# A change to a kernel

A Trainium2 kernel in raw Bass. Each change is traced through the code before it is run; then its result is given, and at the end why.

## The inputs

From the reference program:

~~~python
D_MODEL = 1024
BATCH = 1
SEQ = 512
DEPTH = 1
CHUNK = 64
MIX_WIDTH = D_MODEL
POOL_WIDTH = MIX_WIDTH // 2
POOL_WINDOWS = (2, 4, 8, 16)
POOL_GROUPS = len(POOL_WINDOWS)
POOL_GROUP_DIM = POOL_WIDTH // POOL_GROUPS
ATTN_WIDTH = MIX_WIDTH - POOL_WIDTH
HEAD_DIM = 64
N_Q_HEADS = ATTN_WIDTH // HEAD_DIM
N_KV_HEADS = 2
GQA_GROUP = N_Q_HEADS // N_KV_HEADS
KV_WIDTH = N_KV_HEADS * HEAD_DIM
WINDOW = 128
WINDOW_CHUNKS = max(1, int(round(WINDOW / CHUNK)))
IN_WIDTH = POOL_WIDTH + ATTN_WIDTH + 2 * KV_WIDTH
PEER_HEADS = 8
PEER_NKEYS = 128
PEER_EXPERTS = PEER_NKEYS * PEER_NKEYS
PEER_TOPK = 16
PEER_QDIM = 256
PEER_HALF = PEER_QDIM // 2
PEER_TOKEN_BLOCK = 128
PLE_DIM = 256
LN_EPS = 1e-5
DEEPNORM_ALPHA = (2.0 * DEPTH) ** 0.25
DEEPNORM_BETA = (8.0 * DEPTH) ** -0.25
kernel_name = "hybrid_pool_swa_peer_deepnorm"
_drawn_inputs = setup_inputs
def setup_inputs(seed: int = 0) -> dict:
    key = jax.random.key(seed)
    ks = jax.random.split(key, 24)
    f32 = jnp.float32
    D = D_MODEL
    nrm = lambda k, shape, sc: jax.random.normal(k, shape, f32) * sc
    return {
        "x": nrm(ks[0], (BATCH, SEQ, D), 1.0),
        "p": nrm(ks[1], (DEPTH, BATCH, SEQ, PLE_DIM), 1.0),
        "ln_in_g": 1.0 + nrm(ks[2], (D,), 0.02),
        "ln_in_b": nrm(ks[3], (D,), 0.02),
        "w_in": nrm(ks[4], (DEPTH, D, IN_WIDTH), D ** -0.5),
        "pool_w": nrm(ks[5], (DEPTH, POOL_GROUPS, POOL_GROUP_DIM, POOL_GROUP_DIM), POOL_GROUP_DIM ** -0.5),
        "pool_scale": 1.0 + nrm(ks[6], (DEPTH, POOL_WIDTH), 0.02),
        "attn_sinks": nrm(ks[7], (DEPTH, N_Q_HEADS), 0.5),
        "w_o": nrm(ks[8], (DEPTH, MIX_WIDTH, D), MIX_WIDTH ** -0.5 * DEEPNORM_BETA),
        "ln1_g": 1.0 + nrm(ks[9], (DEPTH, D), 0.02),
        "ln1_b": nrm(ks[10], (DEPTH, D), 0.02),
        "peer_wq": nrm(ks[11], (DEPTH, D, PEER_HEADS * PEER_QDIM), D ** -0.5),
        "peer_subkeys": nrm(ks[12], (DEPTH, PEER_HEADS, 2, PEER_NKEYS, PEER_HALF), PEER_HALF ** -0.5),
        "peer_u": nrm(ks[13], (DEPTH, PEER_EXPERTS, D), D ** -0.5),
        "peer_v": nrm(ks[14], (DEPTH, PEER_EXPERTS, D), DEEPNORM_BETA),
        "ple_w": nrm(ks[15], (DEPTH, PLE_DIM, D), PLE_DIM ** -0.5 * DEEPNORM_BETA),
        "ple_gate_w": nrm(ks[16], (DEPTH, D, D), D ** -0.5),
        "ple_gate_b": nrm(ks[17], (DEPTH, D), 0.01),
        "ln2_g": 1.0 + nrm(ks[18], (DEPTH, D), 0.02),
        "ln2_b": nrm(ks[19], (DEPTH, D), 0.02),
    }
def setup_inputs(seed=0):
    import zlib
    import numpy as np
    out = dict(_drawn_inputs(seed))
    spreads = {}
    factors = {'pool_scale': 2.742,
     'attn_sinks': 18.644,
     'ple_gate_b': 57.938,
     'ln2_g': 8.472,
     'ln2_b': 8.285}
    for name, (base, spread) in spreads.items():
        noise = np.random.default_rng([zlib.crc32(name.encode()), seed]).standard_normal(out[name].shape)
        drawn = base * np.exp(spread * noise) if base else spread * noise
        out[name] = __import__('jax').numpy.asarray(drawn.astype(out[name].dtype))
    for name, factor in factors.items():
        out[name] = (out[name] * factor).astype(out[name].dtype)
    return out
~~~

## The kernel

This version passes the check below. Parts that the changes do not touch are left out, as marked.

~~~python
from contextlib import ExitStack
import numpy as np
import concourse.bass as bass
from concourse import mybir
F32 = mybir.dt.float32
F16 = mybir.dt.float16
U32 = mybir.dt.uint32
ALU = mybir.AluOpType
ACT = mybir.ActivationFunctionType
AX = mybir.AxisListType
P = 128
D = 1024
T = 512
TT = T // P
ND = TT - 1
TD = ND * P
KD = D // P
HALF = 512
CHUNK = 64
# ... lines 20 to 26 left out
K = 16
NKEY = 128
N_IN, N_O, N_Q, N_G, N_U = 10, 8, 16, 8, 128
COLUMNS = ("k", "v", "q0", "q1", "u0", "q2", "u1", "q3", "u2", "u3")
# ... lines 31 to 34 left out
T_G = T_Q + N_Q
T_U = T_G + N_G
AREA = 21500
RING = 4
SPLIT_AHEAD = 2
LOAD_AHEAD = 6
S_ACT = 16.0
S_W = 256.0
# ... lines 43 to 50 left out
U_GATES = TD // 8
# ... lines 52 to 58 left out
T_ALL = T_LATE + N_LATE
# ... lines 60 to 66 left out
ROW_RING = 8
# ... lines 68 to 72 left out
BATCH = 16
# ... lines 74 to 82 left out
class Tile:
    def __init__(self, c, k=0, it=0):
        self.c, self.k, self.it = c, k, it
        self.n = c + k * it if k else c
        self.slot = c % RING
        self.round = c // RING + (k // RING) * it if k else c // RING
    def plus(self, d):
        return Tile(self.c + d, self.k, self.it)
    @property
    def scale(self):
        is_v = self.c >= T_LATE - 2 or T_BOTH + 3 <= self.c and (self.c - T_BOTH) % 2 == 1
        return S_V if is_v else S_W
class Tally:
    def __init__(self, eng, sem):
        self.eng, self.sem, self.count, self.turns = eng, sem, 0, 0
    def mark(self, instruction):
        instruction.then_inc(self.sem, 1)
        self.count += 1
    def settle(self):
        self.eng.wait_ge(self.sem, self.turns + self.count)
    def link(self, instruction):
        self.mark(instruction)
        self.settle()
def at_least(eng, sem, value):
    if isinstance(value, int) and value <= 0:
        return
    eng.wait_ge(sem, value)
def layer(nc, tiles, u_rows, v_rows, x, ple_in, ple_w, norms, gate_b, small, pool_w, subkeys, alibi, ident, iota_oh, iota_k,
          out):
    gelu_dram = nc.dram_tensor("gelu_scratch", [STORED, P, VG, TD], F32, kind="Internal").ap()
    gates_dram = nc.dram_tensor("gates_scratch", [GCH, P, P, TOK], F32, kind="Internal").ap()
    with ExitStack() as ctx:
        def sb(name, shape, dt=F32):
            return ctx.enter_context(nc.sbuf_tensor(name, shape, dt))
        def sem(name):
            return ctx.enter_context(nc.semaphore(name))
        bank = ctx.enter_context(nc.psum_tensor("bank", [P, 8, HALF], F32))
        raw = sb("raw", [P, RING, D])
        cut = sb("cut", [P, RING, 2, D], F16)
# ... lines 122 to 140 left out
        iota_oh_sb = sb("iota_oh_sb", [P, NKEY], F16)
        iota_k_sb = sb("iota_k_sb", [P, K * K], F16)
        area = sb("area", [P, AREA])
        taken = [0]
        def part(shape, dt=F32):
            size = int(np.prod(shape)) * (2 if dt == F16 else 4) // 4
            a = area[:, taken[0]:taken[0] + size]
            taken[0] += size
            assert taken[0] <= AREA, taken
            if dt != F32:
                a = a.bitcast(dt)
            names = "abcd"[:len(shape)]
            if len(shape) > 1:
                a = a.rearrange(f"p ({' '.join(names)}) -> p {' '.join(names)}",
                                **{c: s for c, s in zip(names, shape)})
            return a
# ... lines 157 to 188 left out
        half_h = part([2, TT, K], F16)
        top_h = part([2 * TT * K, 2], F16)
        hit = part([2 * TT, K * K], F16)
        taken[0] = max(taken[0], 2 * P * TOK + 2 * BATCH * NKEY + 8 * TD)
# ... lines 193 to 196 left out
        rows = part([4, TD], F16)
        staged = part([2, 4, BATCH, 2], F16)
# ... lines 199 to 204 left out
        onehot = ple_gate[:, :, :].rearrange("p a b -> p (a b)").bitcast(F16).rearrange(
            "p (s t n) -> p s t n", s=4, t=BATCH)
        sparse_sum = ple_gate[:, 2 * ND:, :].rearrange("p a n -> p (a n)")
        expert_rows = [*(ple_sb[:, 2 * s:2 * s + 2, :].rearrange("p a n -> p (a n)") for s in range(4)),
                       *(norm_rows[:, s, :] for s in range(2)),
                       *(area[:, AREA - (s + 1) * D:AREA - s * D] for s in range(2))]
        assert taken[0] <= AREA - 2 * D
        expert_f = sb("expert_f", [P, HK])
        expert_id = sb("expert_id", [P, HK], U32)
        dots_now = sb("dots_now", [P, 24])
        dots = sb("dots", [P, HK])
        sparse_w = sb("sparse_w", [P, HK])
# ... lines 217 to 224 stand in the diff
        gelu_in = part([2, VG, TD])
        gates_in = part([2, GCH, VG, TOK])
        weight = part([RING, TD])
        weight_cut = part([RING, 2, TD], F16)
        ident_in, small_in, consts_in, tables_in, ple_loaded, subkeys_in, norms_in = (sem(n) for n in (
            "ident_in", "small_in", "consts_in", "tables_in", "ple_loaded", "subkeys_in", "norms_in"))
        x_in = [sem(f"x_in{t}") for t in range(TT)]
        tile_in = [sem(f"tile_in{s}") for s in range(RING)]
        hi_cut, lo_cut, tile_used = sem("hi_cut"), sem("lo_cut"), sem("tile_used")
        raw_scaled = sem("raw_scaled")
        columns_out = sem("columns_out")
        stats_done, rstd_done, norm_done = sem("stats_done"), sem("rstd_done"), sem("norm_done")
        shift_done, centred, rows_scaled = sem("shift_done"), sem("centred"), sem("rows_scaled")
        turned, turned_hi, turned_lo = sem("turned"), sem("turned_hi"), sem("turned_lo")
        gained_by_dve, gained_by_act = sem("gained_by_dve"), sem("gained_by_act")
        pads_zero, v_turned, v_band_done = sem("pads_zero"), sem("v_turned"), sem("v_band_done")
        s_done, s_out, max_done, exp_done, probs_done = (sem(n) for n in (
            "s_done", "s_out", "max_done", "exp_done", "probs_done"))
        probs_turned, probs_T_done, pv_done, o_hi, o_lo = (sem(n) for n in (
            "probs_turned", "probs_T_done", "pv_done", "o_hi", "o_lo"))
        pool_d_done, pool_prod, pool_own, scale_done, y_hi, y_lo = (sem(n) for n in (
            "pool_d_done", "pool_prod", "pool_own", "scale_done", "y_hi", "y_lo"))
        mix_done, resid_done = sem("mix_done"), sem("resid_done")
        scores_done, scores_out = sem("scores_done"), sem("scores_out")
        ple_prod, ple_out, gate_prod, gate_lin, gate_biased, gate_sig, gated, ple_added = (sem(n) for n in (
            "ple_prod", "ple_out", "gate_prod", "gate_lin", "gate_biased", "gate_sig", "gated", "ple_added"))
        rows_in = [sem(f"rows_in{s}") for s in range(ROW_RING)]
        ids_done, rows_used, dots_done, dots_gelu = (sem(n) for n in (
            "ids_done", "rows_used", "dots_done", "dots_gelu"))
        picks_done, gate_shift, gate_exp, gates_done = (sem(n) for n in (
            "picks_done", "gate_shift", "gate_exp", "gates_done"))
# ... lines 256 to 261 stand in the diff
        gelu_loaded = [sem(f"gelu_loaded{s}") for s in range(2)]
        weight_done, weight_hi, weight_lo = sem("weight_done"), sem("weight_hi"), sem("weight_lo")
        experts_done, final_sum, final_done, stored = (sem(n) for n in (
            "experts_done", "final_sum", "final_done", "stored"))
        final_scaled, pool_final = sem("final_scaled"), sem("pool_final")
        dve_own = sem("dve_own")
        block = ctx.enter_context(nc.Block())
        @block.sync
        def _(sp):
            def load(t):
                at_least(sp, lo_cut, t.plus(1 - RING).n)
                src = tiles[t.n] if isinstance(t.n, int) else tiles[bass.ds(t.n, 1)].rearrange("a p n -> (a p) n")
                sp.dma_start(raw[:, t.slot, :], src).then_inc(tile_in[t.slot], 16)
            def store_gelu(group, slot, expert):
                sp.wait_ge(columns_out, N_IN + N_Q + 1 + expert)
                dst = gelu_dram[group, :, slot, :] if isinstance(group, int) else \
                    gelu_dram[bass.ds(group, 1), :, slot, :].rearrange("a p t -> (a p) t")
                sp.dma_start(dst, gelu_out[:, slot, :]).then_inc(gelu_stored[slot], 16)
            def load_gates(group, first, parity):
                at_least(sp, weight_done, VG * (group - 1))
                sp.dma_start(gates_in[:, parity],
                             gates_dram[:, :, bass.ds(first, VG), :].rearrange("c p e t -> p c e t")
                             ).then_inc(gates_loaded[parity], 16)
            def load_gelu(group, parity):
                src = gelu_dram[group] if isinstance(group, int) else \
                    gelu_dram[bass.ds(group, 1)].rearrange("a p e t -> (a p) e t")
                sp.dma_start(gelu_in[:, parity], src).then_inc(gelu_loaded[parity], 16)
            def load_norms(stage):
                at_least(sp, norm_done, TT * stage)
# ... lines 291 to 304 left out
            sp.dma_start(iota_oh_sb[:], iota_oh).then_inc(tables_in, 16)
# ... lines 306 to 325 left out
            def store_gates(chunk, s, target):
                sp.wait_ge(gates_out, target)
                dst = gates_dram[chunk] if isinstance(chunk, int) else \
                    gates_dram[bass.ds(chunk, 1)].rearrange("a p n t -> (a p) n t")
                sp.dma_start(dst, gate_chunk[:, s]).then_inc(gates_stored[s], 16)
            def build_gates(it):
                for s in range(2):
                    for j in range(4):
                        c = e0 + 4 * s + j
                        load(Tile(T_U + c + LOAD_AHEAD, 8, it))
                        store_gelu(e0 // 4 + s + 2 * it, j, c + 8 * it)
                        if j == 1 and s == 1:
                            store_gates(2 * it, 0, 16 * it + 8)
                        if j == 1 and s == 0 and not (isinstance(it, int) and it == 0):
                            store_gates(2 * it - 1, 1, 16 * it)
# ... lines 341 to 394 left out
            def store_rows(t, cols):
                sp.dma_start(out[t * P:(t + 1) * P, cols], hn[:, t, cols]).then_inc(stored, 16)
# ... lines 397 to 405 left out
        def _(pool):
# ... lines 407 to 421 left out
            for g in range(GROUPS):
# ... lines 423 to 437 left out
                nc.gpsimd.tensor_tensor(pool_d[:, g, :], pool_d[:, g, :], u[:, PAD:],
                                        ALU.subtract).then_inc(pool_d_done, 1)
            add_b(1)
            pool.wait_ge(lo_cut, POOL_FIRST)
            with pool.Fori(0, POOL_TILES // 4) as it:
                for j in range(4):
                    t = Tile(POOL_FIRST + j, 4, it)
                    pool.wait_ge(hi_cut, t.n + 1)
                    pool.wait_ge(tile_used, t.n - RING + 1)
                    nc.gpsimd.tensor_tensor(cut[:, t.slot, 1, :], raw[:, t.slot, :], cut[:, t.slot, 0, :],
                                            ALU.subtract).then_inc(lo_cut, 1)
# ... lines 449 to 465 left out
        def _(pe):
            def ple_products(first):
                for b in (first, first + 1):
                    at_least(pe, ple_out, b - 1)
                    for k in range(2):
                        mm = nc.tensor.matmul(bank[:, 4 + b % 2, :], ple_in_sb[:, k, (b // 2) * P:(b // 2 + 1) * P],
                                              ple_w_sb[:, k, (b % 2) * HALF:(b % 2 + 1) * HALF],
                                              start=(k == 0), stop=(k == 1))
                    mm.then_inc(ple_prod, 1)
            def turn(stage, mine=range(2 * TT)):
                for i in mine:
# ... lines 477 to 481 left out
                    for k in range(4):
                        last = nc.tensor.transpose(bank[:, turn_bank(stage, i), k * P:(k + 1) * P],
                                                   hn[:, t, (4 * kh + k) * P:(4 * kh + k + 1) * P], ident_sb[:])
                    last.then_inc(turned, 1)
            def turn_columns():
                pe.wait_ge(centred, TT)
                for k in range(KD):
                    if k == KD - 1:
                        pe.wait_ge(gained_by_dve, 1)
                    for t in range(TT):
                        last = nc.tensor.transpose(bank[:, turn_bank(0, k), t * P:(t + 1) * P],
                                                   hn[:, t, k * P:(k + 1) * P], ident_sb[:])
                    last.then_inc(turned, 1)
            def columns(t, index, parity, width=T, first_bank=4, as_turned=False):
                pe.wait_ge(lo_cut, t.n + 1)
                at_least(pe, columns_out, index - 1)
                for k in range(KD):
# ... lines 499 to 501 left out
                    dst = bank[:, first_bank + parity, 0:width]
                    nc.tensor.matmul(dst, w[0], hT[:, 0, k, 0:width], start=(k == 0), stop=False)
                    nc.tensor.matmul(dst, w[0], hT[:, 1, k, 0:width], start=False, stop=False)
                    last = nc.tensor.matmul(dst, w[1], hT[:, 0, k, 0:width], start=False, stop=(k == KD - 1))
                last.then_inc(tile_used, 1)
            def tokens(t, lhs, first, last_tile, count=None, token_tiles=TT):
                pe.wait_ge(lo_cut, t.n + 1)
                for tt in range(token_tiles):
                    for step, (a, b) in enumerate(((0, 0), (0, 1), (1, 0))):
                        for h in range(2):
                            mm = nc.tensor.matmul(bank[:, 2 * tt + h, :], lhs(a)[:, tt * P:(tt + 1) * P],
                                                  cut[:, t.slot, b, h * HALF:(h + 1) * HALF],
                                                  start=(first and step == 0), stop=(last_tile and step == 2))
                    if count is not None and tt < token_tiles - 1:
                        mm.then_inc(count, 1)
                mm.then_inc(tile_used, 1)
            def tokens_in_turn(run, lhs, count, token_tiles, ready=None):
                for tt in range(token_tiles):
                    for i, t in enumerate(run):
                        if tt == 0:
                            pe.wait_ge(lo_cut, t.n + 1)
                            if ready is not None:
                                pe.wait_ge(weight_lo, ready + i)
                        for step, (a, b) in enumerate(((0, 0), (0, 1), (1, 0))):
                            for h in range(2):
                                mm = nc.tensor.matmul(bank[:, 2 * tt + h, :], lhs(i, a)[:, tt * P:(tt + 1) * P],
                                                      cut[:, t.slot, b, h * HALF:(h + 1) * HALF],
                                                      start=False, stop=(i == len(run) - 1 and step == 2))
                        if count is not experts_done and tt == token_tiles - 1:
                            mm.then_inc(tile_used, 1)
                        elif i == len(run) - 1:
                            mm.then_inc(count, 1)
            def values():
                pe.wait_ge(columns_out, 2)
                for c in range(NCH):
                    last = nc.tensor.transpose(bank[:, 6 + c // 4, (c % 4) * P:(c % 4 + 1) * P],
                                               vT[:, c * CHUNK:c * CHUNK + P], ident_sb[:])
                last.then_inc(v_turned, 1)
            def attn_scores(m):
# ... lines 541 to 544 left out
                for c in range(NCH):
                    last = nc.tensor.matmul(
# ... lines 547 to 549 left out
                last.then_inc(s_done, 1)
            def turn_probs(m, pooled=0):
# ... lines 552 to 554 left out
                for t in range(TT):
                    last = nc.tensor.transpose(bank[:, 2 + m % 2, t * P:(t + 1) * P], probs[:, m % 2, t, :],
                                               ident_sb[:])
                last.then_inc(probs_turned, 1)
            def attend(m):
# ... lines 560 to 564 left out
                for c in range(NCH):
                    last = nc.tensor.matmul(bank[r, 6 + j % 2, c * CHUNK:(c + 1) * CHUNK], v_band[:, c, r],
                                            probs_T[:, m % 2, c * CHUNK:(c + 1) * CHUNK],
                                            start=True, stop=True, skip_group_check=True)
                last.then_inc(pv_done, 1)
# ... lines 570 to 619 left out
            def first_mix(t):
                pe.wait_ge(lo_cut, t.n + 1)
                pe.wait_ge(o_lo, 1)
                free = {0: (s_out, 8), 1: (y_lo, GROUPS), 2: (columns_out, N_IN), 3: (o_lo, PAIRS)}
                for tt in (0, 2, 1, 3):
                    pe.wait_ge(*free[tt])
                    for step, (a, b) in enumerate(((0, 0), (0, 1), (1, 0))):
                        for h in range(2):
                            mm = nc.tensor.matmul(bank[:, 2 * tt + h, :], mixT[:, a, 0, tt * P:(tt + 1) * P],
                                                  cut[:, t.slot, b, h * HALF:(h + 1) * HALF],
                                                  start=(step == 0), stop=False)
                mm.then_inc(tile_used, 1)
# ... lines 632 to 648 left out
            def key_scores(hp, j, index):
                pe.wait_ge(columns_out, index + 1)
                at_least(pe, scores_out, hp - 1)
                for t in range(TT):
                    last = nc.tensor.matmul(bank[:, 6 + j % 2, t * P:(t + 1) * P],
# ... lines 654 to 657 left out
                last.then_inc(scores_done, 1)
# ... lines 659 to 665 left out
            with pe.Fori(1, N_Q // 4) as it:
# ... lines 667 to 674 left out
            with pe.Fori(0, U_TOPK // 4) as it:
                for j in range(4):
                    columns(Tile(T_U + j, 4, it), u_index + 4 * it + j, j % 2, TD, 6)
            for j in range(U_SOFTMAX):
                columns(Tile(T_U + U_TOPK + j), u_index + U_TOPK + j, j % 2, TD, 6)
            pe.wait_ge(gates_done, 1)
            for w in range(3):
                for t in range(ND):
                    last = nc.tensor.transpose(bank[:, w, t * P:(t + 1) * P], picked[:, w, t, :], ident_sb[:])
                last.then_inc(rows_turned, 1)
            pe.wait_ge(rows_idx, 2)
            pe.wait_ge(rows_done, 1)
            def gate_products(q, b):
                pe.wait_ge(onehot_done, q + 1)
                for four in range(4):
                    at_least(pe, gates_out, 4 * q + four - 3)
# ... lines 691 to 699 stand in the diff
                for s in range(2):
                    for j in range(4):
                        c = U_TOPK + U_SOFTMAX + 4 * s + j
                        columns(Tile(T_U + c, 8, it), u_index + c + 8 * it, j % 2, TD, 6)
                        if j % 2:
                            gate_products(4 * it + 2 * s + j // 2, j // 2)
            build_gates(0)
            with pe.Fori(1, U_GATES // 8) as it:
                build_gates(it)
            for c in range(U_EARLY - U_KEPT, U_EARLY):
                columns(Tile(T_U + c), u_index + c, c % 2, TD, 6)
# ... lines 711 to 714 left out
            def both(e):
                for p in range(8):
# ... lines 717 to 724 left out
                    tokens(t, lambda a, p=p: weight_cut[:, p % RING, a, :], isinstance(i, int) and i == 0, False,
                           None, ND)
            both(0)
            with pe.Fori(1, EIGHTS - 1) as e:
# ... lines 729 to 739 left out
            last = [Tile(T_ALL - RING + i) for i in range(RING)]
            tokens_in_turn(last, lambda i, a: weight_cut[:, i, a, :], experts_done, ND - 1,
                           N_BOTH + N_LATE - RING + 1)
            for h in range(2):
                for i, t in enumerate(last):
                    for step, (a, b) in enumerate(((0, 0), (0, 1), (1, 0))):
                        mm = nc.tensor.matmul(bank[:, 2 * (ND - 1) + h, :],
# ... lines 747 to 749 left out
                mm.then_inc(experts_done, 1)
        @block.scalar
        def _(act):
            def split_hi(t):
                act.wait_ge(tile_in[t.slot], 16 * (t.round + 1))
                at_least(act, tile_used, t.n - RING + 1)
                nc.scalar.activation(cut[:, t.slot, 0, :], raw[:, t.slot, :], ACT.Copy,
                                     scale=t.scale).then_inc(hi_cut, 1)
            def scale_and_split_hi(t):
                act.wait_ge(tile_in[t.slot], 16 * (t.round + 1))
                nc.scalar.activation(raw[:, t.slot, :], raw[:, t.slot, :], ACT.Copy,
                                     scale=S_W).then_inc(raw_scaled, 1)
                act.wait_ge(raw_scaled, t.n - POOL_FIRST + 1)
                act.wait_ge(tile_used, t.n - RING + 1)
                nc.scalar.activation(cut[:, t.slot, 0, :], raw[:, t.slot, :], ACT.Copy).then_inc(hi_cut, 1)
            def take_ple(first):
                for b in (first, first + 1):
                    act.wait_ge(ple_prod, b + 1)
                    nc.scalar.activation(ple_sb[:, b, :], bank[:, 4 + b % 2, :], ACT.Copy).then_inc(ple_out, 1)
            def turn_hi(stage, mine=range(2 * TT)):
                for i in mine:
                    t, kh = i // 2, i % 2
                    act.wait_ge(turned, KD * stage + i + 1)
                    nc.scalar.activation(hT[:, 0, 4 * kh:4 * kh + 4, t * P:(t + 1) * P],
                                         bank[:, turn_bank(stage, i), :].rearrange("p (k t) -> p k t", k=4), ACT.Copy,
                                         scale=S_ACT).then_inc(turned_hi, 1)
            def take(n, dst):
                act.wait_ge(tile_used, n + 1)
                nc.scalar.activation(dst, bank[:, 4 + n % 2, :], ACT.Copy,
                                     scale=1 / (S_W * S_ACT)).then_inc(columns_out, 1)
# ... lines 780 to 787 left out
            def take_probs_T(m):
                act.wait_ge(probs_turned, m + 1)
                at_least(act, pv_done, m - 1)
                nc.scalar.activation(probs_T[:, m % 2, :], bank[:, 2 + m % 2, :], ACT.Copy).then_inc(probs_T_done, 1)
            def take_o(j):
                act.wait_ge(pv_done, 2 * j + 2)
                nc.scalar.activation(mixT[:, 0, j, :], bank[:, 6 + j % 2, :], ACT.Copy,
                                     scale=S_ACT).then_inc(o_hi, 1)
            def roots(stage, i=None):
                order = norm_order(stage)
                mine = range(TT) if i is None else (i,)
                cols = slice(0, TT) if i is None else slice(order[i], order[i] + 1)
                n = norm_batch(stage, i)
                act.wait_ge(stats_done, n + 1)
                nc.scalar.activation(std[:, cols], variance[:, cols], ACT.Sqrt).then_inc(rstd_done, 1)
                act.wait_ge(shift_done, n + 1)
                for m in mine if stage else range(2):
                    t = order[m]
                    nc.scalar.activation(hn[:, t, :], hn[:, t, :], ACT.Identity, bias=shift[:, t:t + 1],
                                         scale=rstd[:, t:t + 1]).then_inc(centred, 1)
            def take_y(g):
                act.wait_ge(pool_prod, g + 1)
                act.wait_ge(scale_done, 1)
                nc.scalar.activation(mixT[:, 0, PAIRS + g, :], bank[:, 2 + g % 2, :], ACT.Copy,
                                     scale=pool_scale_s[:, g:g + 1]).then_inc(y_hi, 1)
            def gain(k):
                act.wait_ge(turned, k + 1)
                nc.scalar.activation(x_turned[:, k, :], bank[:, turn_bank(0, k), :], ACT.Identity,
                                     bias=gain_cols[:, 1, k:k + 1],
                                     scale=gain_cols[:, 0, k:k + 1]).then_inc(gained_by_act, 1)
            def gained_hi(k):
                act.wait_ge(gained_by_act if k % 2 else gained_by_dve, k // 2 + 1)
                nc.scalar.activation(hT[:, 0, k, :], x_turned[:, k, :], ACT.Copy, scale=S_ACT).then_inc(turned_hi, 1)
# ... lines 821 to 845 left out
            for c in range(2):
                nc.scalar.activation(v_band[:, 4 * c:4 * c + 4, :],
                                     bank[:, 6 + c, :].rearrange("p (a b) -> p a b", a=4),
                                     ACT.Copy).then_inc(v_band_done, 1)
# ... lines 850 to 903 left out
            def take_scores(hp, j):
                act.wait_ge(scores_done, hp + 1)
                dst = scores[:, hp, :] if isinstance(hp, int) else \
                    scores[:, bass.ds(hp, 1), :].rearrange("p a n -> p (a n)")
                nc.scalar.activation(dst, bank[:, 6 + j % 2, :], ACT.Copy).then_inc(scores_out, 1)
            def retrieve(it):
                for j in range(4):
                    t = Tile(T_Q + j, 4, it)
                    scale_and_split_hi(t.plus(SPLIT_AHEAD))
                    act.wait_ge(tile_used, t.n + 1)
                    at_least(act, scores_done, 4 * it + j - 1)
                    nc.scalar.activation(queries[:, j % 2, :], bank[:, 4 + j % 2, :], ACT.Copy,
                                         scale=1 / (S_W * S_ACT)).then_inc(columns_out, 1)
# ... lines 917 to 924 left out
            for b in range(8):
                if b < 6:
                    act.wait_ge(gate_prod, b // 2 + 1)
                else:
                    act.wait_ge(tile_used, T_U)
                nc.scalar.activation(ple_gate[:, b, :], bank[:, b, :], ACT.Copy,
                                     scale=1 / (S_W * S_ACT)).then_inc(gate_lin, 1)
            def gelu(t, slot, group=None, used=None, kept=None):
                act.wait_ge(tile_used, t.n + 1)
                dst = gelu_out[:, slot, :]
                if kept is not None:
                    dst = gelu_kept[:, kept, :]
                elif group is not None:
                    at_least(act, gelu_stored[slot], 16 * group)
                else:
                    act.wait_ge(weight_done, used)
                nc.scalar.activation(dst, bank[:, 6 + slot % 2, 0:TD], ACT.Gelu,
                                     scale=1 / (S_W * S_ACT)).then_inc(columns_out, 1)
            for j in range(4):
                scale_and_split_hi(Tile(T_U + j + SPLIT_AHEAD))
                gelu(Tile(T_U + j), j, 0)
            with act.Fori(1, U_TOPK // 4) as it:
                for j in range(4):
                    t = Tile(T_U + j, 4, it)
                    scale_and_split_hi(t.plus(SPLIT_AHEAD))
                    gelu(t, j, it)
            for j in range(U_SOFTMAX):
                t = Tile(T_U + U_TOPK + j)
                scale_and_split_hi(t.plus(SPLIT_AHEAD))
                if j == 1:
                    act.wait_ge(gate_shift, 1)
                    nc.scalar.activation(picked[:, 2], picked[:, 2], ACT.Exp).then_inc(gate_exp, 1)
                if j in (3, 5):
                    for tt in (j - 3, j - 2):
                        act.wait_ge(gate_biased, tt + 1)
                        nc.scalar.activation(ple_gate[:, 2 * tt:2 * tt + 2, :], ple_gate[:, 2 * tt:2 * tt + 2, :],
                                             ACT.Sigmoid).then_inc(gate_sig, 1)
                gelu(t, j % 4, (U_TOPK + j) // 4)
# ... lines 963 to 968 stand in the diff
                    if b == 0 and four == 0:
                        at_least(act, gates_stored[s], 16 * chunk_round)
                    first = BATCH * b + 4 * four
# ... lines 972 to 989 stand in the diff
                gelu(t, j % 4, kept=j)
            def weight_high(i, slot, last_use):
                act.wait_ge(weight_done, i + 1)
                if last_use is not None:
                    act.wait_ge(tile_used, last_use + 1)
                nc.scalar.activation(weight_cut[:, slot, 0, :], weight[:, slot, :], ACT.Copy).then_inc(weight_hi, 1)
            for i in range(2):
                split_hi(Tile(T_BOTH + i + SPLIT_AHEAD))
# ... lines 998 to 1003 left out
            def both(e):
                for p in range(8):
                    t = Tile(T_BOTH + 2 + 16 * e + 2 * p) if isinstance(e, int) else Tile(T_BOTH + 2 + 2 * p, 16, e)
                    i = 8 * e + p
                    no_use = isinstance(i, int) and i + 1 < RING
                    if t.c >= T_LATE - 2:
                        split_hi(Tile(T_LATE + i - N_BOTH + SPLIT_AHEAD))
                        for w in ((i + 1, i + 2) if i == N_BOTH - 2 else (i + 2,)):
                            weight_high(w, w % RING, v_tile(w - RING))
                        continue
                    split_hi(t.plus(SPLIT_AHEAD))
                    weight_high(i + 1, (p + 1) % RING, None if no_use else v_tile(i + 1 - RING))
# ... lines 1016 to 1019 left out
                    split_hi(t.plus(1 + SPLIT_AHEAD))
            both(0)
            with act.Fori(1, len(EIGHT_DOTS)) as e:
# ... lines 1023 to 1027 left out
            def late(e, end=False):
                fixed = isinstance(e, int)
                for v in range(8):
                    t = Tile(T_LATE + 8 * e + v) if fixed else Tile(T_LATE + v, 8, e)
                    if not fixed or t.n + SPLIT_AHEAD < T_ALL:
                        split_hi(t.plus(SPLIT_AHEAD))
                        weight_high(N_BOTH + 8 * e + v + 2, (v + 2) % RING, T_LATE + 8 * e + v + 2 - RING)
# ... lines 1035 to 1040 left out
            def final_normal(i):
                t = norm_order(2)[i]
                act.wait_ge(shift_done, norm_batch(2, 0) + i)
                nc.scalar.activation(hn[:, t, :], hn[:, t, :], ACT.Identity, bias=shift[:, t:t + 1],
                                     scale=rstd[:, t:t + 1]).then_inc(centred, 1)
            with act.Fori(0, N_LATE // 8 - 1) as e:
# ... lines 1047 to 1050 left out
                final_normal(i)
            final_root(TT - 1)
        @block.vector
        def _(dve):
            own = Tally(dve, dve_own)
            def split_lo(t):
                dve.wait_ge(hi_cut, t.n + 1)
                at_least(dve, tile_used, t.n - RING + 1)
# ... lines 1059 to 1064 stand in the diff
                    dve.wait_ge(turned_hi, KD * stage + i + 1)
                    nc.vector.scalar_tensor_tensor(
                        out=hT[:, 1, 4 * kh:4 * kh + 4, t * P:(t + 1) * P],
                        in0=bank[:, turn_bank(stage, i), :].rearrange("p (k t) -> p k t", k=4), scalar=S_ACT,
                        in1=hT[:, 0, 4 * kh:4 * kh + 4, t * P:(t + 1) * P], op0=ALU.mult,
                        op1=ALU.subtract).then_inc(turned_lo, 1)
            def layer_norm(stage, i):
                t = norm_order(stage)[i]
# ... lines 1073 to 1076 left out
            def add_b(stage, i):
                t = norm_order(stage)[i]
                dve.wait_ge(rows_scaled, TT * stage + i + 1)
                at_least(dve, norm_done, TT * stage + i)
                nc.vector.tensor_tensor(hn[:, t, :], hn[:, t, :], norm_rows[:, 1, :], ALU.add).then_inc(norm_done, 1)
            def row_stats(t):
                for h in range(2):
                    own.mark(nc.vector.bn_stats(stats[:, t, 6 * h:6 * h + 6], hn[:, t, h * HALF:(h + 1) * HALF]))
            def row_moments(stage, eps, i=None):
                mine = range(TT) if i is None else (norm_order(stage)[i],)
                cols = slice(mine[0], mine[-1] + 1)
                own.settle()
                for t in mine:
                    own.mark(nc.vector.bn_aggr(moments[:, t, :], stats[:, t, :]))
                own.settle()
                nc.vector.tensor_scalar(variance[:, cols], moments[:, cols, 1], eps, None,
                                        ALU.add).then_inc(stats_done, 1)
                dve.wait_ge(rstd_done, norm_batch(stage, i) + 1)
                r, n = rstd[:, cols], newton[:, cols]
                own.link(nc.vector.reciprocal(r, std[:, cols]))
                own.link(nc.vector.tensor_tensor(n, r, r, ALU.mult))
# ... lines 1098 to 1123 left out
            def take_o(j):
                dve.wait_ge(o_hi, j + 1)
                nc.vector.scalar_tensor_tensor(out=mixT[:, 1, j, :], in0=bank[:, 6 + j % 2, :], scalar=S_ACT,
                                               in1=mixT[:, 0, j, :], op0=ALU.mult,
                                               op1=ALU.subtract).then_inc(o_lo, 1)
            def take_y(g):
                dve.wait_ge(y_hi, g + 1)
                nc.vector.scalar_tensor_tensor(out=mixT[:, 1, PAIRS + g, :], in0=bank[:, 2 + g % 2, :],
                                               scalar=pool_scale_s[:, g:g + 1], in1=mixT[:, 0, PAIRS + g, :],
                                               op0=ALU.mult, op1=ALU.subtract).then_inc(y_lo, 1)
# ... lines 1134 to 1150 left out
            def gained_lo(k):
                dve.wait_ge(turned_hi, k + 1)
                nc.vector.scalar_tensor_tensor(out=hT[:, 1, k, :], in0=x_turned[:, k, :], scalar=S_ACT,
                                               in1=hT[:, 0, k, :], op0=ALU.mult, op1=ALU.subtract).then_inc(turned_lo, 1)
# ... lines 1155 to 1209 left out
            for t in range(TT):
                if t < TT - 1:
                    dve.wait_ge(mix_done, t + 1)
                else:
                    dve.wait_ge(tile_used, T_Q)
# ... lines 1215 to 1230 left out
            def top16(values, index, source, spare):
                rows_n = source.shape[1]
                def settle():
                    own.settle()
                    own.mark(nc.vector.memset(word[:], 0.0))
# ... lines 1236 to 1263 left out
            def pick(head):
                own.settle()
                own.mark(nc.vector.tensor_single_scalar(quarter_i[:, 0], sum_i, 4, ALU.logical_shift_right))
                own.mark(nc.vector.tensor_single_scalar(quarter_i[:, 1], sum_i, 2, ALU.logical_shift_right))
                own.settle()
                own.link(nc.vector.scalar_tensor_tensor(out=half_h[:, 0], in0=quarter_i[:, 1], scalar=float(WIDE - WIDE * K // NARROW),
                                                        in1=quarter_i[:, 0], op0=ALU.add, op1=ALU.max))
                own.link(nc.vector.tensor_scalar(start_f[:, 0], half_h[:, 0], float(NARROW),
                                                 float(WIDE * (K - NARROW)), ALU.mult, ALU.add))
                own.link(nc.vector.scalar_tensor_tensor(out=start_f[:, 1], in0=half_h[:, 0], scalar=float(K),
                                                        in1=start_f[:, 0], op0=ALU.mult, op1=ALU.min))
                own.link(nc.vector.tensor_tensor(half_h[:, 1], sum_i, start_f[:, 1], ALU.subtract))
                rows_n = 2 * TT
                own.link(nc.vector.tensor_tensor(
                    hit.rearrange("p r (m k) -> p r m k", k=K),
                    iota_k_sb[:].rearrange("p (m k) -> p m k", k=K).unsqueeze(1).to_broadcast([P, rows_n, K, K]),
                    half_h.rearrange("p s t k -> p (s t) k").unsqueeze(2).to_broadcast([P, rows_n, K, K]),
                    ALU.is_equal))
                by_pair = hit.rearrange("p r (m k d) -> p (r m) k d", m=K, d=2)
                own.link(nc.vector.tensor_tensor(
                    by_pair, by_pair, top_h.unsqueeze(2).to_broadcast([P, rows_n * K, K // 2, 2]), ALU.mult))
                for width in (K * K // 2, K * K // 4, K * K // 8):
                    own.link(nc.vector.tensor_tensor(hit[:, :, 0:width], hit[:, :, 0:width],
                                                     hit[:, :, width:2 * width], ALU.add))
                for p in range(2):
                    r = slice(TT * p, TT * (p + 1))
                    own.mark(nc.vector.tensor_tensor(picked[:, p, :, K * head:K * (head + 1)], hit[:, r, 0:K],
                                                     hit[:, r, K:2 * K], ALU.add))
                own.mark(nc.vector.tensor_copy(picked[:, 2, :, K * head:K * (head + 1)], sum_v))
                own.settle()
            def top_k(head):
                dve.wait_ge(scores_out, 2 * head + 2)
                top16(top_v.rearrange("p s t k -> p (s t) k"), top_i.rearrange("p s t k -> p (s t) k"),
                      scores[:, 2 * head:2 * head + 2, :].rearrange("p s (t n) -> p (s t) n", t=TT), replaced)
# ... lines 1298 to 1304 stand in the diff
            e_view = picked[:, 2].rearrange("p t (h k) -> p (t h) k", k=K)
            own.link(nc.vector.tensor_copy(e_sum, e_view[:, :, 0]))
            nc.vector.tensor_tensor(e_view, e_view, e_sum.unsqueeze(2).to_broadcast([P, TT * HEADS, K]),
                                    ALU.subtract).then_inc(gate_shift, 1)
            own.link(nc.vector.scalar_tensor_tensor(out=expert_f[:], in0=picked[:, 0, ND, :], scalar=float(NKEY),
                                                    in1=picked[:, 1, ND, :], op0=ALU.mult, op1=ALU.add))
            nc.vector.tensor_copy(expert_id[:], expert_f[:]).then_inc(ids_done, 1)
            def add_gate_b(tt):
                dve.wait_ge(gate_lin, 2 * tt + 2)
# ... lines 1314 to 1318 left out
            own.link(nc.vector.tensor_reduce(e_sum, e_view, AX.X, ALU.add))
            own.link(nc.vector.reciprocal(e_inv, e_sum))
            nc.vector.tensor_tensor(e_view, e_view, e_inv.unsqueeze(2).to_broadcast([P, TT * HEADS, K]),
# ... lines 1322 to 1337 left out
            nc.vector.tensor_scalar(rows[:, 2, :], bank[:, 2, 0:TD], S_G, None, ALU.mult).then_inc(rows_hi, 1)
            dve.wait_ge(rows_hi, 1)
            nc.vector.scalar_tensor_tensor(out=rows[:, 3, :], in0=bank[:, 2, 0:TD], scalar=S_G, in1=rows[:, 2, :],
                                           op0=ALU.mult, op1=ALU.subtract).then_inc(rows_done, 1)
            dve.wait_ge(rows_done, 1)
            dve.wait_ge(rows_idx, 2)
            def dot(j, g_round):
                dve.wait_ge(rows_in[j % ROW_RING], 16 * (g_round + 1))
                own.settle()
                own.mark(nc.vector.memset(word[:], 0.0))
                slot = expert_rows[j % ROW_RING]
                nc.vector.tensor_tensor_reduce(slot, slot, hn[:, ND, :], 1.0, 0.0, ALU.mult, ALU.add,
                                               dots_now[:, j:j + 1]).then_inc(rows_used, 1)
            def keep_dots(first, count):
# ... lines 1352 to 1371 stand in the diff
                        c = U_TOPK + U_SOFTMAX + 4 * s + j
                        if j % 2 == 0:
                            q = 4 * it + 2 * s + j // 2
# ... lines 1375 to 1381 stand in the diff
            keep_dots(0, 8)
            before = own.count
            def build_gates_loop(it):
                own.turns, own.count = GATES_OWN * (it - 1), before
                build_gates(it, False)
                keep_dots(8 * it, 8)
                assert own.count - before == GATES_OWN, own.count - before
            with dve.Fori(1, U_GATES // 8) as it:
                build_gates_loop(it)
            own.turns, own.count = 0, before + GATES_OWN * (U_GATES // 8 - 1)
            for c in range(U_KEPT):
                split_lo(Tile(T_BOTH - U_KEPT + c + SPLIT_AHEAD))
                for j in range(KEPT_DOTS * c // U_KEPT, KEPT_DOTS * (c + 1) // U_KEPT):
                    dot(j, (U_GATES + j) // ROW_RING)
            keep_dots(U_GATES, KEPT_DOTS)
            def make_weight(i, slot, parity, rounds, values, ready, target):
                dve.wait_ge(gates_loaded[parity], 16 * (rounds + 1))
                dve.wait_ge(ready, target)
                at_least(dve, weight_lo, i - RING + 1)
                nc.vector.tensor_tensor(
                    weight[:, slot, :].rearrange("p (c t) -> p c t", t=TOK),
                    values.rearrange("p (c t) -> p c t", t=TOK),
                    gates_in[:, parity, :, slot, :], ALU.mult).then_inc(weight_done, 1)
            def make_both(e, q):
                i = 8 * e + q
                make_weight(i, q % RING, (q // 4) % 2, e + q // 8, gelu_out[:, q % VG, :], columns_out,
                            N_IN + N_Q + U_EARLY + i + 1)
            def make_late(e, q):
                parity, rounds = (q // 4) % 2, e + q // 8
                if isinstance(e, int) and 8 * e + q >= N_LATE - U_KEPT:
                    make_weight(N_BOTH + 8 * e + q, q % RING, parity, EIGHTS + rounds,
# ... lines 1413 to 1416 left out
            def weight_low(i, slot):
                dve.wait_ge(weight_hi, i + 1)
                nc.vector.tensor_tensor(weight_cut[:, slot, 1, :], weight[:, slot, :], weight_cut[:, slot, 0, :],
                                        ALU.subtract).then_inc(weight_lo, 1)
# ... lines 1421 to 1578 left out
def _tables():
# ... lines 1580 to 1586 left out
    onehot = np.broadcast_to(np.arange(NKEY, dtype=np.float16)[None, :], (P, NKEY))
    keys = np.broadcast_to(np.repeat(np.arange(K, dtype=np.float16), K)[None, :], (P, K * K))
    return alibi, counts, np.eye(P, dtype=np.float32), onehot, keys
def kernel(x, p, ln_in_g, ln_in_b, w_in, pool_w, pool_scale, attn_sinks, w_o, ln1_g, ln1_b, peer_wq,
# ... lines 1591 to 1593 left out
    alibi, counts, ident, onehot, keys = _tables()
# ... lines 1595 to 1602 left out
    cols = [named[name] for name in COLUMNS]
    w_in = w_in[:, np.concatenate(cols)]
    rows = [pool_n + pc for pc in pair_cols] + [np.arange(pool_n)]
# ... lines 1606 to 1642 left out
~~~

## The check

Each version is built for the chip and then run in the instruction-level simulator with its race detector on. The run must end, and the outputs must be finite and agree with the reference within bounds. A version can fail by a data race, a semaphore race, a deadlock, NaN or inf, wrong values, a read of memory that it has not written, or a refusal by the build. The simulator fills memory that was never written with NaN and refuses most reads of bytes that still belong to an earlier tile. The race detector takes semaphore waits and drains, with what follows from them, as order. Queue order serves between TensorE's matmuls and transposes, except in the row-tile case below; on another engine it does not order a compute instruction's write after an earlier compute instruction's read, whatever the distance. It also counts as data races, when nothing orders them, two engines on one PSUM bank and 32-partition quadrant, reads included; two matmuls from different row tiles of one tiling mode into one bank and quadrant; and two Pool instructions in which different Q7 cores both read or both write the same 16 partitions, the cores being counted from each operand's start partition. A wait on an engine's compute instruction covers its earlier compute instructions. Most reads of SBUF or PSUM bytes last written under another tensor's name are refused, padding included.

## Change 1, to the kernel above

~~~diff
--- before.py
+++ after.py
@@ -217,8 +217,7 @@
         sparse_w_now = sb("sparse_w_now", [P, 24])
         taken[0] = 0
         gate_chunk = part([2, P, TOK])
-        onehot_hi = part([2, BATCH, NKEY], F16)
-        onehot_lo = part([2, BATCH, NKEY], F16)
+        onehot_parts = part([2, 2 * BATCH, NKEY], F16).rearrange("p b (w t) n -> p b w t n", w=2)
         gelu_kept = part([U_KEPT, TD])
         assert taken[0] <= picks_at
         taken[0] = 0
@@ -256,6 +255,7 @@
         rows_turned, rows_idx, rows_hi, rows_done = (sem(n) for n in (
             "rows_turned", "rows_idx", "rows_hi", "rows_done"))
         onehot_done, gates_prod, gates_out = sem("onehot_done"), sem("gates_prod"), sem("gates_out")
+        staged_done = sem("staged_done")
         gelu_stored = [sem(f"gelu_stored{s}") for s in range(VG)]
         gates_stored = [sem(f"gates_stored{s}") for s in range(2)]
         gates_loaded = [sem(f"gates_loaded{s}") for s in range(2)]
@@ -691,9 +691,9 @@
                     for u in range(4):
                         t = 4 * four + u
                         dst = bank[:, four, u * P:(u + 1) * P]
-                        nc.tensor.matmul(dst, onehot[:, b, t, :], onehot_hi[:, b, t, :],
+                        nc.tensor.matmul(dst, onehot[:, b, t, :], onehot_parts[:, b, 0, t, :],
                                          start=True, stop=False, skip_group_check=True)
-                        mm = nc.tensor.matmul(dst, onehot[:, b, t, :], onehot_lo[:, b, t, :],
+                        mm = nc.tensor.matmul(dst, onehot[:, b, t, :], onehot_parts[:, b, 1, t, :],
                                               start=False, stop=True, skip_group_check=True)
                     mm.then_inc(gates_prod, 1)
             def build_gates(it):
@@ -963,6 +963,11 @@
             for w in range(2):
                 act.wait_ge(rows_turned, w + 1)
                 nc.scalar.activation(rows[:, w, :], bank[:, w, 0:TD], ACT.Copy).then_inc(rows_idx, 1)
+            def stage(q, b):
+                at_least(act, onehot_done, q - 1)
+                nc.scalar.activation(staged[:, b],
+                                     rows[:, :, bass.ds(BATCH * q, BATCH)].unsqueeze(3).to_broadcast([P, 4, BATCH, 2]),
+                                     ACT.Copy).then_inc(staged_done, 1)
             def take_gates(q, b, s, chunk_round):
                 for four in range(4):
                     act.wait_ge(gates_prod, 4 * q + four + 1)
@@ -972,18 +977,24 @@
                     nc.scalar.activation(gate_chunk[:, s, :, first:first + 4].rearrange("p n t -> p t n"),
                                          bank[:, four, :].rearrange("p (t n) -> p t n", t=4),
                                          ACT.Copy).then_inc(gates_out, 1)
-            def build_gates(it):
+            def build_gates(it, last=False):
                 for s in range(2):
                     for j in range(4):
                         c = U_TOPK + U_SOFTMAX + 4 * s + j
                         t = Tile(T_U + c, 8, it)
                         split_hi(t.plus(SPLIT_AHEAD))
                         gelu(t, j, c // 4 + 2 * it)
+                        if j % 2 == 0 and not (last and s == 1 and j == 2):
+                            stage(4 * it + 2 * s + j // 2 + 1, 1 - j // 2)
                         if j % 2:
                             take_gates(4 * it + 2 * s + j // 2, j // 2, s, it)
+            act.wait_ge(rows_done, 1)
+            nc.scalar.activation(staged[:, 0], rows[:, :, 0:BATCH].unsqueeze(3).to_broadcast([P, 4, BATCH, 2]),
+                                 ACT.Copy).then_inc(staged_done, 1)
             build_gates(0)
-            with act.Fori(1, U_GATES // 8) as it:
+            with act.Fori(1, U_GATES // 8 - 1) as it:
                 build_gates(it)
+            build_gates(U_GATES // 8 - 1, True)
             for j in range(U_KEPT):
                 t = Tile(T_BOTH - U_KEPT + j)
                 split_hi(t.plus(SPLIT_AHEAD))
@@ -1059,6 +1070,12 @@
                 nc.vector.scalar_tensor_tensor(out=cut[:, t.slot, 1, :], in0=raw[:, t.slot, :], scalar=t.scale,
                                                in1=cut[:, t.slot, 0, :], op0=ALU.mult,
                                                op1=ALU.subtract).then_inc(lo_cut, 1)
+            def split_lo_pair(t):
+                dve.wait_ge(hi_cut, t.n + 2)
+                at_least(dve, tile_used, t.n + 1 - RING + 1)
+                nc.vector.scalar_tensor_tensor(out=cut[:, t.slot:t.slot + 2, 1, :], in0=raw[:, t.slot:t.slot + 2, :],
+                                               scalar=t.scale, in1=cut[:, t.slot:t.slot + 2, 0, :], op0=ALU.mult,
+                                               op1=ALU.subtract).then_inc(lo_cut, 2)
             def turn_lo(stage):
                 for i in range(2 * TT):
                     t, kh = i // 2, i % 2
@@ -1298,7 +1315,7 @@
                 add_sides()
                 top16(sum_v, sum_i, sums, sums_rep)
                 pick(head)
-            GATES_OWN = 25
+            GATES_OWN = 13
             dve.wait_ge(tables_in, 16 * 3)
             for head in range(HEADS):
                 top_k(head)
@@ -1352,20 +1369,18 @@
                 dve.wait_ge(rows_used, first + count)
                 own.link(nc.vector.tensor_copy(dots[:, bass.ds(first, count)], dots_now[:, 0:count]))
             def onehots(q, b, first):
-                shape = [P, BATCH, NKEY // 2, 2]
-                pairs = lambda tile: tile.rearrange("p t (n d) -> p t n d", d=2)
+                shape = [P, 2, BATCH, NKEY // 2, 2]
+                pairs = lambda tile: tile.rearrange("p w t (n d) -> p w t n d", d=2)
+                keys = iota_oh_sb[:].rearrange("p (n d) -> p n d", d=2).unsqueeze(1).unsqueeze(1).to_broadcast(shape)
+                cols = [staged[:, b, w:w + 2].unsqueeze(3).to_broadcast(shape) for w in (0, 2)]
+                dve.wait_ge(staged_done, q + 1)
                 if not first:
                     dve.wait_ge(gates_prod, 4 * q - 4)
-                own.link(nc.vector.tensor_copy(
-                    staged[:, b], rows[:, :, bass.ds(BATCH * q, BATCH)].unsqueeze(3).to_broadcast([P, 4, BATCH, 2])))
-                cols = [staged[:, b, w].unsqueeze(2).to_broadcast(shape) for w in range(4)]
-                keys = iota_oh_sb[:].rearrange("p (n d) -> p n d", d=2).unsqueeze(1).to_broadcast(shape)
-                own.mark(nc.vector.tensor_tensor(pairs(onehot[:, b]), keys, cols[0], ALU.is_equal))
-                own.mark(nc.vector.tensor_tensor(pairs(onehot[:, 2]), keys, cols[1], ALU.is_equal))
-                own.settle()
-                own.mark(nc.vector.tensor_tensor(pairs(onehot_hi[:, b]), pairs(onehot[:, 2]), cols[2], ALU.mult))
-                nc.vector.tensor_tensor(pairs(onehot_lo[:, b]), pairs(onehot[:, 2]), cols[3],
-                                        ALU.mult).then_inc(onehot_done, 1)
+                own.link(nc.vector.tensor_tensor(pairs(onehot[:, b:3:2 - b]), keys, cols[0], ALU.is_equal))
+                nc.vector.tensor_tensor(
+                    pairs(onehot_parts[:, b]),
+                    onehot[:, 2].rearrange("p t (n d) -> p t n d", d=2).unsqueeze(1).to_broadcast(shape),
+                    cols[1], ALU.mult).then_inc(onehot_done, 1)
             def build_gates(it, first):
                 for s in range(2):
                     for j in range(4):
@@ -1375,7 +1390,7 @@
                             if not (first and s == 0 and j == 0):
                                 dve.wait_ge(onehot_done, q)
                             onehots(q, j // 2, first and s == 0)
-                        split_lo(Tile(T_U + c + SPLIT_AHEAD, 8, it))
+                            split_lo_pair(Tile(T_U + c + SPLIT_AHEAD, 8, it))
                         dot(4 * s + j, it)
             dve.wait_ge(lo_cut, POOL_FIRST + POOL_TILES)
             build_gates(0, True)
~~~

### Trace

1. Hunks in order.
- Allocation: `onehot_hi` and `onehot_lo` become one `onehot_parts` viewed `[p, b, w, t, n]`.
- Semaphore: `staged_done` is new.
- TensorE: the two right operands become `onehot_parts[:, b, 0/1, t, :]`.
- ScalarE: `stage` is new, a first `staged[:, 0]` copy stands before the loop, and the last trip is peeled.
- VectorE: `split_lo_pair` is new, with `lo_cut` raised by 2. `GATES_OWN` goes from 25 to 13. `onehots` loses its copy and does two instructions in place of four. The split runs on even `j` only.

2. Space and layout. Two parts of 2·16·128 fp16 equal one of 2·32·128 fp16, so `gelu_kept` stays where it was. With w outside t, `onehot_parts[:, b, 0, t, :]` is a contiguous run of 128 fp16. VectorE writes w=0 from `staged` row 2 and w=1 from row 3, the old hi and lo. Consistent.

3. Operand shapes in `onehots`. `onehot[:, b:3:2 - b]` gives 0:3:2, slots 0 and 2, for b=0, and 1:3:1, slots 1 and 2, for b=1. Rows 0 and 1 of `staged` go to slots b and 2, as before. The shape has four free dims, while a tensor_tensor carries three. In the column operand w steps 32 elements and t steps 2 over 16, so w and t fold into one dim of 32. The keys fold (n, d) contiguous. The output folds t, n, d. The multiply's first input folds to a step-0 dim and one run of 2048. Every operand fits three dims once folded; whether the builder folds is not shown. In `stage`, `[P, 4, 16, 2]` has three free dims and lies in SBUF, which is legal for ScalarE.

4. Is `GATES_OWN` right? Each `onehots` formerly marked four times (one copy, two compares, one multiply) and now once. Four calls per trip remove 12, and 25 − 12 = 13. It agrees.

5. Does `slot:slot + 2` wrap past RING? The pair's first tile is T_U + c + 2 with c = U_TOPK + U_SOFTMAX + 4s + j, j in {0, 2}. `gelu(t, j, c // 4 + 2 * it)` treats c as aligned to 4. `T_Q` is left out; with 10 + 8 tiles ahead of it, T_Q = 18 and T_U = 42, so the slot is 0 for j=0 and 2 for j=2. No wrap under that layout, and the scale is S_W for both.

6. Can the paired split deadlock? Call the even tile t0. VectorE waits hi_cut ≥ t0+4, meaning tiles t0+2 and t0+3 have their high part. ScalarE does t0+2 at j=0, then `gelu(t0)`, then `stage`, then t0+3 at j=1. `gelu(t0)` needs tile_used ≥ t0+1; that tile's `lo_cut` came with the previous pair (t0, t0+1), or, for the first t0, from GpSimd. Tile t0+3 was loaded six tiles ahead, at t0−3, which needed only lo_cut ≥ t0. The `tile_used` wait for the pair is t0+2+1−4+1 = t0, already reached. TensorE runs columns t0 and t0+1, then the products for q. VectorE puts `onehots(q)` before the pair, so nothing circles. The increment by 2 keeps the total of `lo_cut` equal to the tile count; the Trainium skill speaks of compute increments of 1 and says nothing on whether 2 is refused.

7. Steady-state `staged`. At trip Q, ScalarE calls `stage(Q + 1, 1 - b)` and waits onehot_done ≥ Q, so onehots 0..Q−1 are complete. The last reader of slot 1−b was Q−1, which is covered. VectorE waits staged_done ≥ q+1: q=0 from the preamble, q=1 from trip 0, q=23 from the last call made. U_GATES = 384/8 = 48, so there are 6 trips and q runs to 23. The skip at `last`, s=1, j=2 avoids q=24. Fori runs 1..4, and trip 5 is peeled with integers giving the same slots and rounds. Counts match.

8. `onehot` slot 2 is rewritten each q. `dve.wait_ge(onehot_done, q)` precedes it, and the link settles the compare before the multiply. Slot b and `onehot_parts[:, b]` wait gates_prod ≥ 4q−4, so the products of q−2 are finished. Ordered.

9. The moved read of `rows` is next. Who writes it? Rows 2 and 3 come from VectorE: `rows[:, 2, :]` with rows_hi, waited on, then `rows[:, 3, :]` with `then_inc(rows_done, 1)`. Rows 0 and 1 come from ScalarE itself: `nc.scalar.activation(rows[:, w, :], bank[:, w, 0:TD], ACT.Copy).then_inc(rows_idx, 1)`. In the old code the reader was VectorE, after `dve.wait_ge(rows_idx, 2)`. Now the reader is ScalarE: `act.wait_ge(rows_done, 1)` and then an activation whose input is `rows[:, :, 0:BATCH]`, all four rows.

10. Does rows_done ≥ 1 imply rows_idx ≥ 2? On VectorE the order is the instruction raising rows_done, then `dve.wait_ge(rows_done, 1)`, and only then `dve.wait_ge(rows_idx, 2)`. The rows_idx wait follows the increment, so rows_done carries nothing about the ScalarE writes. VectorE works from bank 2, and ScalarE from banks 0 and 1. TensorE's `pe.wait_ge(rows_idx, 2)` gates the products, which come later still. Lines 1322 to 1337 are partly left out; nothing printed there orders rows_idx.

11. Does ScalarE's own queue order it? Between the writes of rows 0 and 1 and the first staged copy stand only function definitions and the rows_done wait; the two writes and the read are adjacent activations. The SBUF write of rows[:, 1, 0:16] may be in flight when the next activation reads. The Trainium skill, in the Vector engine page, measures a same-engine read-after-write without a semaphore as stale, including a ScalarE case. Between compute instructions of one engine the check grants queue order to TensorE only. This same kernel waits on `raw_scaled` between two ScalarE activations for that reason. The bytes `rows[:, 0:2, 0:16]` are thus written and read with no order between them.

12. Later `stage` calls read further columns of rows. `stage(1, 1)` also comes before any `take_gates`; its preceding waits on hi_cut's inputs and tile_used do not name rows_idx. After the first gates_prod wait TensorE's rows_idx wait covers the rest.

13. Weighing: the pairing, counts, slots and `staged` double buffer close. The unfinished item is the preamble copy on ScalarE, whose `act.wait_ge(rows_done, 1)` covers rows 2 and 3 but not its own rows 0 and 1. That is a property of the wait graph, so it holds on every schedule. Lesser risks are a build objection to the unfolded four-dim operands or to the increment of 2. The forecast is a data race on `rows`.

Verdict before the run: it fails with a data race (chance of passing: 14 in 100).

### Result

The version failed with a data race.

~~~text
RaceCondition: Single-core race (core 0)
READ(area) without proper synchronization with prior op WRITE(area) which is Activation instruction #317, but this READ is only synchronized with Activation instructions through #314.
Prior Instruction I-6892 : ACT Activation wait:S[rows_turned]>=1 out=[dt.float16@area_set+33920:[[43000, 128], [1, 384]]] in=[dt.float32@bank_set:[[4096, 128], [1, 384]], 0, 1, 0] func=ActivationFunctionType.Copy  update:S[rows_idx]++1
Current Instruction I-6896 : ACT Activation wait:S[rows_done]>=1 out=[dt.float16@area_set+35456:[[43000, 128], [1, 128]]] in=[dt.float16@area_set+33920:[[43000, 128], [384, 4], [1, 16], [0, 2]], 0, 1, 0] func=ActivationFunctionType.Copy  update:S[staged_done]++1
~~~

## Trying a fix

Steps 9 to 11 found this fault: I-6892 is the ScalarE write of `rows` row 0 (33920), raising `rows_idx`; I-6896 is the first `staged` copy, reading four rows from 33920 after waiting only for `rows_done`. The copy needs `rows_idx` at 2, which also orders later `stage` reads.

~~~diff
--- before.py
+++ after.py
@@ -989,4 +989,5 @@
                         if j % 2:
                             take_gates(4 * it + 2 * s + j // 2, j // 2, s, it)
+            act.wait_ge(rows_idx, 2)
             act.wait_ge(rows_done, 1)
             nc.scalar.activation(staged[:, 0], rows[:, :, 0:BATCH].unsqueeze(3).to_broadcast([P, 4, BATCH, 2]),
~~~

Both ScalarE row writes have raised `rows_idx` before the copy starts, and `rows_done` still covers rows 2 and 3. The wait cannot circle: those activations need only `rows_turned`, and no count changes. What remains is whatever the first race hid in the loop: the paired split, the strided `onehot` write, or `lo_cut` raised by 2. Their printed waits and the 13 marks per trip agree, so a pass is likely. Chance of passing: 83 in 100.

The patched version passed the check.

The run confirms the cure: the copy into `staged` now waits for both ScalarE row writes as well as `rows_done`; the patched version was not run on a chip. It gives up only ScalarE's freedom to start that copy before its row writes complete; the whole change stays. Moving VectorE's `rows_idx` wait ahead of its row 3 write would also serve, since `rows_done` would then imply both. No run tested any other hunk alone.

## Why change 1 failed

The deciding rule comes from the check: between compute instructions of one engine, queue order serves only between TensorE's matmuls and transposes, and there not for two matmuls from different row tiles of one tiling mode into one bank and quadrant, so a ScalarE read of bytes that ScalarE wrote needs a drain, or a semaphore wait from which the write's completion follows.

Before the change VectorE made the staging copy, behind `dve.wait_ge(rows_idx, 2)`; that wait stayed on VectorE when the reader moved.

On a chip: the Trainium skill's Vector engine page measures same-engine reads without a semaphore as stale on VectorE, and for a ScalarE accumulator output used as the next `scale`. A plain ScalarE copy read by a following copy is not that measured case, and another activation, row 1's, lies between the named pair, so harm is possible but not settled; not run.

The trace in hindsight. Steps 9 to 11 decided it, and they hold on who writes rows 0 and 1 and what `rows_done` implies. Step 10 is wrong in a detail: lines 1322 to 1337 are left out entirely, not partly, so nothing could be read there.

Recounted: 25 − 12 = 13; `U_GATES` = 384/8 = 48; 6 trips; 24 onehots, q up to 23, with one preamble copy and 23 `stage` calls.

Step 5 rested on the left-out `T_Q`, and step 3 left the folding of four free dims open. The patched version keeps the paired split, the increment by 2, the four-dim operands and `GATES_OWN`, and differs from the failing one by one wait, so the check accepts them together. Step 12 is wrong to leave `stage(1, 1)` uncovered: the `gelu` before it waits on `tile_used` for a tile whose columns TensorE issues after `pe.wait_ge(rows_idx, 2)`, so that read was already ordered in the failing version. The added wait was needed for the first copy alone.

To carry over. When a read moves to another engine, order it after every write that the old reader's waits covered, by the same wait or by one that implies it, including writes that the new engine made itself, for which an explicit drain of that engine serves too: outside TensorE the check does not take queue order alone as completion of a compute instruction.
